# A change to a kernel

A Trainium2 kernel in raw Bass. Each change is traced through the code before it is run; then its result is given, and at the end why.

## The inputs

From the reference program:

~~~python
D_MODEL = 1024
BATCH = 1
SEQ = 512
DEPTH = 1
MEM_TOKENS = 256
D_FF = 2816
NORM_EPS = 1e-6
GDN_HEADS = 4
GDN_HEAD_DIM = 128
GDN_WIDTH = GDN_HEADS * GDN_HEAD_DIM
GDN_CONV = 4
GDN_CHUNK = 64
MOBA_HEADS = 4
MOBA_HEAD_DIM = 64
MOBA_WIDTH = MOBA_HEADS * MOBA_HEAD_DIM
MOBA_BLOCK = 256
MOBA_TOPK = 3
MOBA_Q_BLOCK = 128
MEM_HEADS = 4
MEM_HEAD_DIM = 64
MEM_WIDTH = MEM_HEADS * MEM_HEAD_DIM
D_MIX = GDN_WIDTH + MOBA_WIDTH + MEM_WIDTH
IN_SPLITS = (GDN_WIDTH, GDN_WIDTH, GDN_WIDTH, GDN_WIDTH, GDN_HEADS, GDN_HEADS,
             MOBA_WIDTH, MOBA_WIDTH, MOBA_WIDTH, MEM_WIDTH)
kernel_name = "hymba_gdn_moba_macaron_layer"
_drawn_inputs = setup_inputs
def setup_inputs(seed: int = 0) -> dict:
    key = jax.random.key(seed)
    ks = jax.random.split(key, 24)
    f32 = jnp.float32
    L = DEPTH
    d_in = sum(IN_SPLITS)
    def dense(k, fan_in, fan_out):
        return jax.random.normal(k, (L, fan_in, fan_out), f32) * fan_in ** -0.5
    def gain(k, n):
        return 1.0 + 0.02 * jax.random.normal(k, (L, n), f32)
    dt = jnp.exp(jax.random.uniform(ks[8], (L, GDN_HEADS), f32, math.log(1e-3), math.log(1e-1)))
    return {
        "x": jax.random.normal(ks[0], (BATCH, SEQ, D_MODEL), f32),
        "mem": jax.random.normal(ks[1], (BATCH, MEM_TOKENS, D_MODEL), f32),
        "ffn1_norm": gain(ks[2], D_MODEL),
        "ffn1_w_gate": dense(ks[3], D_MODEL, D_FF),
        "ffn1_w_up": dense(ks[4], D_MODEL, D_FF),
        "ffn1_w_down": dense(ks[5], D_FF, D_MODEL),
        "mix_norm": gain(ks[6], D_MODEL),
        "w_in": dense(ks[7], D_MODEL, d_in),
        "gdn_conv_w": jax.random.normal(ks[9], (L, GDN_CONV, 3 * GDN_WIDTH), f32) * GDN_CONV ** -0.5,
        "gdn_a_log": jnp.log(jax.random.uniform(ks[10], (L, GDN_HEADS), f32, 1.0, 16.0)),
        "gdn_dt_bias": dt + jnp.log(-jnp.expm1(-dt)),
        "gdn_out_norm": gain(ks[11], GDN_HEAD_DIM),
        "moba_q_norm": gain(ks[12], MOBA_HEAD_DIM),
        "moba_k_norm": gain(ks[13], MOBA_HEAD_DIM),
        "mem_norm": gain(ks[14], D_MODEL),
        "w_mem_kv": dense(ks[15], D_MODEL, 2 * MEM_WIDTH),
        "mem_q_norm": gain(ks[16], MEM_HEAD_DIM),
        "mem_k_norm": gain(ks[17], MEM_HEAD_DIM),
        "w_out": dense(ks[18], D_MIX, D_MODEL),
        "ffn2_norm": gain(ks[19], D_MODEL),
        "ffn2_w_gate": dense(ks[20], D_MODEL, D_FF),
        "ffn2_w_up": dense(ks[21], D_MODEL, D_FF),
        "ffn2_w_down": dense(ks[22], D_FF, D_MODEL),
    }
def setup_inputs(seed=0):
    import zlib
    import numpy as np
    out = dict(_drawn_inputs(seed))
    spreads = {}
    factors = {'ffn1_norm': 5.773,
     'mix_norm': 4.022,
     'gdn_out_norm': 20.352,
     'moba_q_norm': 196.241,
     'moba_k_norm': 144.86,
     'mem_norm': 32.981,
     'mem_q_norm': 27.458,
     'mem_k_norm': 33.616,
     'ffn2_norm': 34.517}
    for name, (base, spread) in spreads.items():
        noise = np.random.default_rng([zlib.crc32(name.encode()), seed]).standard_normal(out[name].shape)
        drawn = base * np.exp(spread * noise) if base else spread * noise
        out[name] = __import__('jax').numpy.asarray(drawn.astype(out[name].dtype))
    for name, factor in factors.items():
        out[name] = (out[name] * factor).astype(out[name].dtype)
    return out
~~~

## The kernel

This version passes the check below. Parts that the changes do not touch are left out, as marked.

~~~python
from contextlib import ExitStack
import concourse.bass as bass
from concourse import mybir
F32 = mybir.dt.float32
F32R = mybir.dt.float32r
ALU = mybir.AluOpType
ACT = mybir.ActivationFunctionType
AX = mybir.AxisListType
P = 128
T = 512
NC_ = T // P
D = 1024
# ... lines 13 to 16 left out
H = 4
# ... lines 18 to 23 left out
U_FIRST, U_MEM = 0, 2
PIECES = [0, 2, 4, 6, 8]
NP = len(PIECES) - 1
U_IN = 2 + 3 * FG
U_OUT = U_IN + 12
# ... lines 29 to 32 left out
C_ID, C_UP, C_ONE, C_NEG, C_LEV = 0, P, 2 * P, 3 * P, 4 * P
# ... lines 34 to 37 left out
S_CONV = 4 * KD
S_OG = S_CONV + 12 * 4
# ... lines 40 to 43 left out
def build(nc, stream, x_in, mem_in, ab_in, small_in, const_in, out):
    with ExitStack() as ctx:
# ... lines 46 to 57 left out
        def sem(name):
            return ctx.enter_context(nc.semaphore(name))
        x, _, _ = place("x", [P, KD, T])
        ahi, a_hi0, _ = place("ahi", [P, KD, T], F32R)
        alo, a_lo0, _ = place("alo", [P, KD, T], F32R)
# ... lines 63 to 71 left out
        rtm, _, _ = place("rtm", [P, 3, NC_])
# ... lines 73 to 75 left out
        newt, _, _ = place("stat_newton", [P, 48])
        inv0, _, _ = place("stat_inv", [P, 48])
        rqk, _, _ = place("rqk", [P, 8, NC_])
        ratt, _, _ = place("ratt", [P, 6, NC_, 2])
        rmk, _, _ = place("rmk", [P, 2, MC, 2])
        gain_qk, _, _ = place("gain_qk", [P, 2])
        gates, _, _ = place("gates", [P, 16, 16])
# ... lines 83 to 88 left out
        qkv, _, _ = place("qkv", [P, 12, T])
# ... lines 90 to 93 left out
        mv, _, _ = place("mv", [P, NC_, M])
        ck, _, _ = place("ck", [P, 2, M])
        cv, _, _ = place("cv", [P, MC, M])
        kt, kt_at, _ = place("kt", [P, NC_, H, P])
        pt, pt_at, _ = place("pt", [P, NC_, H, P])
        xt, xt_at, _ = place("xt", [P, NC_, H, P])
# ... lines 100 to 108 left out
        slot = (U_OUT - 1) % RING * 2048 * 4
# ... lines 110 to 115 left out
        ptr = [place("ptr0", [P, NC_, P], at=a_hi0 + 2 * T * 4)[0],
               place("ptr1", [P, NC_, P], at=a_hi0 + 3 * T * 4)[0],
               rbc[:].rearrange("p (c t) -> p c t", c=NC_)]
        rsb, _, nxt = place("rsb", [P, H, P], at=a_lo0)
        vsb, _, nxt = place("vsb", [P, H, P], at=nxt)
        state, _, _ = place("state", [P, 2, H, P], at=nxt)
# ... lines 122 to 136 left out
        x_hi, x_lo, x_sq = (ahi, ahi, ahi2), (alo, alo, alo2), (sqx, sqx, sqx2)
        abt, _, _ = place("abt", [8, T], at=dec_at)
        assert nxt <= top
        psum = [ctx.enter_context(nc.psum_tensor(f"bank{i}", [P, T], F32)) for i in range(8)]
        ident, upper = cst[:, C_ID:C_ID + P], cst[:, C_UP:C_UP + P]
        ones, negmask = cst[:, C_ONE:C_ONE + P], cst[:, C_NEG:C_NEG + P]
        headsel = cst[:, C_SEL:C_SEL + 2]
        def level(l):
            return cst[:, C_LEV + l * P:C_LEV + (l + 1) * P]
        def over_heads(ap):
            return ap.unsqueeze(1).broadcast_to([P, H, P])
        def heads(bank):
            return psum[bank][:, :].rearrange("p (h t) -> p h t", h=H)
        def col(c):
            return small[:, c:c + 1]
        (G_A, G_B, G_NEG, G_EXP, G_LN, G_G, G_EB, G_BETA, G_GC, G_GL, G_GT, G_EG, G_EGL, G_ET,
# ... lines 153 to 158 stand in the diff
            return gates[:, n, :].rearrange("p (h c) -> p h c", h=H)
        def gcol(n, h, c):
            return gates[:, n, h * NC_ + c:h * NC_ + c + 1]
        cst_in, masks_in, small_sem, ab_sem, out_done = (
            sem(n) for n in ("cst_in", "masks_in", "small_sem", "ab_sem", "out_done"))
        mem_sems = [sem(f"mem_in{i}") for i in range(2)]
        w0_in = [sem(f"w0_in{i}") for i in range(NP - 1)]
        half_in = [sem(f"half_in{i}") for i in range(3)]
        warm_ready = sem("warm_ready")
        piece_hi, piece_lo = sem("piece_hi"), sem("piece_lo")
        gain_ready, cv_raw = sem("gain_ready"), sem("cv_raw")
        x_sem = [sem(f"x_in{i}") for i in range(NP)]
        raw_in = [sem(f"raw_in{i}") for i in range(RAW)]
        w_hi, w_lo, w_used = sem("w_hi"), sem("w_lo"), sem("w_used")
        cv_ready = sem("cv_ready")
        dve_chain = sem("dve_chain")
        ab_hi, ab_lo = sem("ab_hi"), sem("ab_lo")
        mem_hi, mem_lo, mem_sq, mem_sum, mem_stat = (
            sem(n) for n in ("mem_hi", "mem_lo", "mem_sq", "mem_sum", "mem_stat"))
        ck_ps, cv_ps, rm_ready = (sem(n) for n in ("ck_ps", "cv_ps", "rm_ready"))
        ck_raw, ck_sq, rmk_ready, ckbc_ps, ck_ready = (
            sem(n) for n in ("ck_raw", "ck_sq", "rmk_ready", "ckbc_ps", "ck_ready"))
        mean_ready, root_ready = sem("mean_ready"), sem("root_ready")
        a_hi, a_lo, sq_ready, stat_done = sem("a_hi"), sem("a_lo"), sem("sq_ready"), sem("stat_done")
        rtm_ready, rbc_ps, r_ready = sem("rtm_ready"), sem("rbc_ps"), sem("r_ready")
        gate_done, gate_scaled, silu_done, up_done = (
            sem(n) for n in ("gate_done", "gate_scaled", "silu_done", "up_done"))
        silu_scaled, h_done, h_hi, h_lo = sem("silu_scaled"), sem("h_done"), sem("h_hi"), sem("h_lo")
        down_done, x_added = sem("down_done"), sem("x_added")
        p_done, p_evac, conv_done, qkv_ready = sem("p_done"), sem("p_evac"), sem("conv_done"), sem("qkv_ready")
        sqk_ready, sqk_used, z_ready = sem("sqk_ready"), sem("sqk_used"), sem("z_ready")
        sqa_ready, sqa_used = sem("sqa_ready"), sem("sqa_used")
        ab_ps, ab_sb, ab_tm = sem("ab_ps"), sem("ab_sb"), sem("ab_tm")
        g_dve, g_act, g_pe = sem("g_dve"), sem("g_act"), sem("g_pe")
        gates_ready, rqk_ready, ratt_ready = sem("gates_ready"), sem("rqk_ready"), sem("ratt_ready")
        prep_ps = [sem(f"prep_ps{i}") for i in range(5)]
        dpre, dexp, eg_ready = sem("dpre"), sem("dexp"), sem("eg_ready")
        kt_ready, bv_ready, qe_ready, at_ready, pt_ready = (
            sem(n) for n in ("kt_ready", "bv_ready", "qe_ready", "at_ready", "pt_ready"))
        mkbc_ps, mk_ready = sem("mkbc_ps"), sem("mk_ready")
        b_ready, bt_ps, xt_ps, xt_sb, y_ps, y_sb, xyx_ps, x_upd = (
            sem(n) for n in ("b_ready", "bt_ps", "xt_ps", "xt_sb", "y_ps", "y_sb", "xyx_ps", "x_upd"))
        sum_ready = sem("sum_ready")
        s_ps, nm_ready, exp_done, pr_ready, pt_ps, pt_sb, pv_done, yb_hi, yb_lo = (
            sem(n) for n in ("s_ps", "nm_ready", "exp_done", "pr_ready", "pt_ps", "pt_sb", "pv_done",
# ... lines 204 to 211 stand in the diff
            return parts[:, s, k * width + c0:k * width + c0 + n]
        LAST = LEVELS - 1
        def n_x(pair, l, j):
            return 2 * (LEVELS * pair + l) + j
        def n_t(pair, l, j):
            return 2 * (LEVELS * pair + l - 1) + j
        def n_y(pair, l, j):
            return 2 * (LAST * pair + l - 1) + j
# ... lines 220 to 225 stand in the diff
        A_PREP, A_LEVEL0, A_LEVEL, A_SCAN = 0, 4, 5, 19
        jobs = [(kind, h, c) for c in range(NC_) for kind in ("moba", "mem") for h in range(H)]
        NJ = len(jobs)
        JC = 2 * H
        block = ctx.enter_context(nc.Block())
        @block.sync
        def _(sp):
            def part(u, c0, c1, done):
                sp.dma_start(raw[:, u % RAW, c0:c1], stream[u:u + 1, :, c0:c1].rearrange("o p n -> (o p) n")
                             ).then_inc(done, 16)
            sp.dma_start(small[:], small_in).then_inc(small_sem, 16)
# ... lines 237 to 244 left out
            sp.wait_ge(w_lo, 1)
# ... lines 246 to 249 left out
            sp.wait_ge(w_lo, 2)
# ... lines 251 to 254 left out
            with sp.Fori(2, UNITS // RAW) as i:
                for s in range(RAW):
                    sp.wait_ge(w_lo, RAW * i + (s + 1 - RAW))
# ... lines 258 to 264 left out
        def _(pool):
            period = RAW * RING
            MIX = U_IN // period * period + period
            MIX_END = (U_OUT + 2) // period * period + period
            def split(u, count):
                pool.wait_ge(w_hi, count + 1)
                nc.gpsimd.tensor_tensor(wlo[:, u % RING, :], raw[:, u % RAW, :],
                                        whi[:, u % RING, :].bitcast(F32), ALU.subtract).then_inc(w_lo, 1)
            nc.gpsimd.memset(warm[:].bitcast(F32), 0.0).then_inc(warm_ready, 1)
            pool.wait_ge(w_lo, EARLY)
# ... lines 275 to 279 left out
            def masks(pair, l):
                for j in range(2):
                    if l == 0:
                        pool.wait_ge(at_ready, 2 * pair + j + 1)
                        if pair == 1:
                            pool.wait_ge(w_used, U_OUT)
# ... lines 286 to 296 left out
            for l in range(LEVELS):
                masks(0, l)
                if l in (3, 5):
                    u = U_OUT + (l - 3) // 2
# ... lines 301 to 303 left out
            for u in range(U_OUT + 2, MIX_END):
# ... lines 305 to 309 left out
        def _(act):
            A = nc.scalar
            def weight_hi(u, count=None, loads=None):
# ... lines 313 to 317 left out
                A.activation(whi[:, u % RING, :], raw[:, u % RAW, :], ACT.Copy).then_inc(w_hi, 1)
# ... lines 319 to 328 left out
            def part_hi(u, c0, c1, landed, count, done):
                act.wait_ge(landed, count)
                A.activation(whi[:, u % RING, c0:c1], raw[:, u % RAW, c0:c1], ACT.Copy).then_inc(done, 1)
            def x_high(stage, gain, d):
                A.activation(x_hi[stage][:, d, :], x[:, d, :], ACT.Copy, scale=col(gain + d)).then_inc(a_hi, 1)
            def x_square(stage, d):
                A.activation(x_sq[stage][:, d, :], x[:, d, :], ACT.Square).then_inc(sq_ready, 1)
# ... lines 336 to 348 left out
            A.activation(gain_qk[:, 0:1], col(S_MQ), ACT.Copy, scale=col(S_MK)).then_inc(gain_ready, 1)
            A.activation(gain_qk[:, 1:2], col(S_CQ), ACT.Copy, scale=col(S_CK)).then_inc(gain_ready, 1)
            for d in range(KD):
                x_square(0, d)
            for i in range(2):
                act.wait_ge(mem_sems[i], 16)
                for k in range(4 * i, 4 * i + 4):
                    A.activation(memhi[:, k, :], memx[:, k, :], ACT.Copy, scale=col(S_GMEM + k)).then_inc(mem_hi, 1)
# ... lines 357 to 361 left out
            A.activation(memsq[:, :, :], memx[:, :, :], ACT.Square).then_inc(mem_sq, 1)
            act.wait_ge(ab_sem, 16)
            A.activation(abhi[:], abr[:], ACT.Copy).then_inc(ab_hi, 1)
# ... lines 365 to 367 left out
            for j in range(2):
                A.activation(ck[:, j, :], psum[4 + j][:, 0:M], ACT.Copy).then_inc(ck_raw, 1)
                A.activation(mksq[:, j, :], psum[4 + j][:, 0:M], ACT.Square).then_inc(ck_sq, 1)
            def ffn_last(f, units):
# ... lines 372 to 377 left out
                for a in range(2):
                    act.wait_ge(h_done, 2 * i + (n0 + a + 1))
                    A.activation(hhi[:, a, :], gbuf[:, a, :], ACT.Copy).then_inc(h_hi, 1)
                for u in units:
                    weight_hi(u)
            def ffn_pair(f, j):
                n0, u0 = 2 * FG * f, U_FFN[f]
                for b in range(2):
# ... lines 386 to 392 left out
                    for a in range(2):
                        act.wait_ge(h_done, 4 * j + (n0 + 2 * b + a + 1))
                        A.activation(hhi[:, 2 * b + a, :], gbuf[:, a, :], ACT.Copy).then_inc(h_hi, 1)
# ... lines 396 to 402 left out
            for n in range(9):
# ... lines 404 to 408 left out
                if n == 8:
                    act.wait_ge(g_dve, 4)
                    A.activation(gate(G_EG, 3), gate(G_GC, 3), ACT.Exp).then_inc(g_act, 1)
# ... lines 412 to 414 left out
                    A.activation(gate(G_LB), gate(G_EB), ACT.Ln).then_inc(g_act, 1)
                for q in (2 * n, 2 * n + 1):
                    if q < 12:
                        act.wait_ge(conv_done, q + 1)
                        A.activation(qkv[:, q, :], cout[:, q % 2, :], ACT.Silu).then_inc(qkv_ready, 1)
                        if q < 8:
# ... lines 421 to 423 left out
                            A.activation(sqk[:, q % 4, :], qkv[:, q, :], ACT.Square).then_inc(sqk_ready, 1)
                    else:
# ... lines 426 to 430 left out
                        A.activation(sqa[:, t % 4, :], src, ACT.Square).then_inc(sqa_ready, 1)
                if n == 5:
                    sqrt(4, 32)
                if n == 6:
                    act.wait_ge(g_dve, 1)
                    A.activation(gate(G_EXP), gate(G_NEG), ACT.Exp).then_inc(g_act, 1)
                    A.activation(gate(G_EB), gate(G_B), ACT.Exp, scale=-1.0).then_inc(g_act, 1)
                    A.activation(rowmax[:], small[:, S_ALOG:S_ALOG + H], ACT.Exp).then_inc(g_act, 1)
                    act.wait_ge(g_dve, 2)
                    A.activation(gate(G_LN), gate(G_EXP), ACT.Ln).then_inc(g_act, 1)
            def prep_decay(c):
# ... lines 442 to 444 left out
                A.activation(heads(g), heads(g), ACT.Exp).then_inc(eg_ready, 1)
            def prep_keys(c):
                act.wait_ge(prep_ps[3], c + 1)
                for h in range(H):
                    A.activation(kt[:, c, h, :], heads(PREP_BANKS[c][1])[:, h, :], ACT.Copy,
                                 scale=gcol(G_ET, h, c)).then_inc(kt_ready, 1)
                act.wait_ge(prep_ps[4], c + 1)
                for h in range(H):
                    A.activation(qkv[:, 8 + h, c * P:(c + 1) * P], heads(PREP_BANKS[c][2])[:, h, :],
                                 ACT.Copy, scale=gcol(G_IRK, h, c)).then_inc(bv_ready, 1)
            def level_copy(pair, l, j):
                t, y = INV_BANKS[pair][j]
                act.wait_ge(xt_ps, n_t(pair, l, j) + 1)
                A.activation(xt[:, 2 * pair + j, :, :], heads(t), ACT.Copy).then_inc(xt_sb, 1)
                if l <= LAST:
                    act.wait_ge(y_ps, n_y(pair, l, j) + 1)
                    A.activation(ysb[pair][:, j, :, :], heads(y), ACT.Copy).then_inc(y_sb, 1)
            def weights_out(a):
                kind, h, c = jobs[a]
                act.wait_ge(nm_ready, a + 1)
                m4 = slice(a % 4, a % 4 + 1)
                rs = rowsum[:, m4]
                if kind == "moba":
                    w = P * (c + 1)
                    A.activation(prob[a % 4][:, 0:w], prob[a % 4][:, 0:w], ACT.Exp, bias=negmax[:, m4],
                                 scale=SLOPES[h], accum_out=rs).then_inc(exp_done, 1)
                else:
                    A.activation(prob[a % 4][:, 0:M], psum[a % 2][:, 0:M], ACT.Exp, bias=negmax[:, m4],
                                 scale=ratt[:, 4 + h // 2, c, h % 2:h % 2 + 1],
                                 accum_out=rs).then_inc(exp_done, 1)
            def attention(s):
                if 2 <= s < NJ + 2:
# ... lines 477 to 479 left out
                    A.activation(ptr[(s - 2) % 3][:, 0:n, :], heads(2)[:, 0:n, :], ACT.Copy).then_inc(pt_sb, 1)
                if s < NJ:
                    weights_out(s)
                if s >= JC + 2 and (s - 2) % JC == 0:
                    c = (s - 2) // JC - 1
                    act.wait_ge(pv_done, JC // 2 * (c + 1))
                    A.activation(ahi[:, 4:8, c * P:(c + 1) * P], heads(3), ACT.Copy).then_inc(yb_hi, 1)
# ... lines 487 to 520 left out
            attention(A_SCAN - 1)
            for a in range(A_SCAN, NJ + 4):
                if a >= A_SCAN + 4 * NC_:
                    attention(a)
                    continue
                c, s = (a - A_SCAN) // 4, (a - A_SCAN) % 4
                if s == 2:
                    act.wait_ge(v_ps, c + 1)
                    if c >= 1:
                        act.wait_ge(o_ps, c)
                    A.activation(vsb[:], heads(5), ACT.Copy).then_inc(v_sb, 1)
                attention(a)
# ... lines 533 to 546 stand in the diff
            weight_hi(U_FFN[1] + 2)
            sqrt(7, NC_)
            with act.Fori(0, FG // 2) as j:
                ffn_pair(1, j)
            ffn_last(1, ())
        @block.vector
        def _(dve):
            V = nc.vector
            links = [0]
            def link(ins):
                links[0] += 1
                ins.then_inc(dve_chain, 1)
                dve.wait_ge(dve_chain, links[0])
            def mean(n, src, dst, scale):
                V.tensor_scalar(dst, src, scale, EPS, ALU.mult, ALU.add).then_inc(mean_ready, 1)
                dve.wait_ge(mean_ready, n + 1)
            def rsqrt(n, width, dst, done):
                m, y, t, i0 = msq_[:, 0:width], root[:, 0:width], newt[:, 0:width], inv0[:, 0:width]
                dve.wait_ge(root_ready, n + 1)
                link(V.reciprocal(i0, y))
                link(V.scalar_tensor_tensor(out=t, in0=m, scalar=-0.5, in1=i0, op0=ALU.mult, op1=ALU.mult))
                link(V.tensor_tensor(t, t, i0, ALU.mult))
                V.scalar_tensor_tensor(out=dst, in0=t, scalar=1.5, in1=i0, op0=ALU.add,
                                       op1=ALU.mult).then_inc(done, 1)
            def x_low(stage, gain, d):
                dve.wait_ge(a_hi, KD * stage + d + 1)
                V.scalar_tensor_tensor(out=x_lo[stage][:, d, :], in0=x[:, d, :], scalar=col(gain + d),
                                       in1=x_hi[stage][:, d, :].bitcast(F32), op0=ALU.mult,
                                       op1=ALU.subtract).then_inc(a_lo, 1)
            def sum_tiles(sq, done):
                link(V.tensor_tensor(sq[:, 0:4, :], sq[:, 0:4, :], sq[:, 4:8, :], ALU.add))
                link(V.tensor_tensor(sq[:, 0:2, :], sq[:, 0:2, :], sq[:, 2:4, :], ALU.add))
                V.tensor_tensor(sq[:, 0, :], sq[:, 0, :], sq[:, 1, :], ALU.add).then_inc(done, 1)
            def x_stat(stage, n):
                dve.wait_ge(sq_ready, KD * (stage + 1))
                sum_tiles(x_sq[stage], sum_ready)
                if stage == 0:
                    mem_low(4, 8)
                    part_lo(2, 0, 1024, piece_hi, NP + 1, piece_lo)
                    part_lo(2, 1024, 2048, w_hi, 3, w_lo)
                dve.wait_ge(stat_done, stage + 1)
                mean(n, psum[STAT_BANKS[stage][0]][:, 0:NC_], msq_[:, 0:NC_], 1.0 / D)
                rsqrt(n, NC_, rtm[:, stage, :], rtm_ready)
# ... lines 590 to 592 left out
                if stage == 0:
                    part_lo(3, 0, 1024, piece_hi, NP + 2, piece_lo)
                    part_lo(3, 1024, 2048, w_hi, 4, w_lo)
# ... lines 596 to 598 left out
            def part_lo(u, c0, c1, split, count, done):
                dve.wait_ge(split, count)
                V.tensor_tensor(wlo[:, u % RING, c0:c1], raw[:, u % RAW, c0:c1],
                                whi[:, u % RING, c0:c1].bitcast(F32), ALU.subtract).then_inc(done, 1)
            def mem_low(k0, k1):
                for k in range(k0, k1):
                    dve.wait_ge(mem_hi, k + 1)
                    V.scalar_tensor_tensor(out=memlo[:, k, :], in0=memx[:, k, :], scalar=col(S_GMEM + k),
                                           in1=memhi[:, k, :].bitcast(F32), op0=ALU.mult,
                                           op1=ALU.subtract).then_inc(mem_lo, 1)
            for i in range(NP):
# ... lines 610 to 612 left out
                else:
                    part_lo(0, 256 * k0, 256 * k1, w_hi, 1, w_lo)
# ... lines 615 to 619 left out
            part_lo(1, 1024, 2048, w_hi, 2, w_lo)
            dve.wait_ge(gain_ready, 2)
            mem_low(0, 4)
            def mem_sums():
                dve.wait_ge(mem_sq, 1)
                link(V.tensor_tensor(memsq[:, 0:4, :], memsq[:, 0:4, :], memsq[:, 4:8, :], ALU.add))
                link(V.tensor_tensor(memsq[:, 0:2, :], memsq[:, 0:2, :], memsq[:, 2:4, :], ALU.add))
                V.tensor_tensor(msum[:, :], memsq[:, 0, :], memsq[:, 1, :], ALU.add).then_inc(mem_sum, 1)
            def mem_norms():
# ... lines 629 to 645 left out
                for j in range(2):
                    V.tensor_tensor(rmk[:, j, :, :], rmk[:, j, :, :],
                                    rmem[:, 0, :].unsqueeze(2).broadcast_to([P, MC, 2]), ALU.mult).then_inc(rmk_ready, 1)
# ... lines 649 to 668 left out
            def ffn_low(n_of, b):
                for a in range(2):
                    dve.wait_ge(h_hi, n_of(a) + 1)
                    V.tensor_tensor(hlo[:, 2 * b + a, :], gbuf[:, a, :], hhi[:, 2 * b + a, :].bitcast(F32),
                                    ALU.subtract).then_inc(h_lo, 1)
            def ffn_add(before, d):
                dve.wait_ge(down_done, before + (d + 1))
                V.scalar_tensor_tensor(out=x[:, d, :], in0=psum[4 + d % 4][:], scalar=0.5, in1=x[:, d, :],
                                       op0=ALU.mult, op1=ALU.add).then_inc(x_added, 1)
            def ffn(f):
# ... lines 679 to 681 left out
                if f == 0:
                    dve.wait_ge(ab_hi, 1)
                    V.tensor_tensor(ablo[:], abr[:], abhi[:].bitcast(F32), ALU.subtract).then_inc(ab_lo, 1)
# ... lines 685 to 711 left out
            def conv(q):
# ... lines 713 to 721 left out
                V.scalar_tensor_tensor(out=o, in0=i[:, 3:3 + T], scalar=col(w + 3), in1=o,
                                       op0=ALU.mult, op1=ALU.add).then_inc(conv_done, 1)
# ... lines 724 to 739 left out
            for c in range(NC_):
                V.scalar_tensor_tensor(out=gate_hc(G_A)[:, :, c], in0=abv[:, c, 0:H], scalar=rtm[:, 1, c:c + 1],
                                       in1=small[:, S_DT:S_DT + H], op0=ALU.mult, op1=ALU.add).then_inc(dve_chain, 1)
# ... lines 743 to 750 left out
            V.tensor_scalar(gate(G_EXP), gate(G_EXP), 1.0, None, ALU.add).then_inc(g_dve, 1)
# ... lines 752 to 764 left out
            V.tensor_tensor(gate(G_GT), gate(G_GL), gate(G_GC), ALU.subtract).then_inc(g_dve, 1)
# ... lines 766 to 772 left out
            rq = rqk[:, 0:H, :].rearrange("p h c -> p (h c)")
# ... lines 774 to 779 left out
            V.tensor_scalar(rq, rq, float(P) ** -0.5, None, ALU.mult).then_inc(gates_ready, 1)
# ... lines 781 to 793 left out
            def prep(c):
# ... lines 795 to 799 left out
                V.tensor_tensor(at_[:, c % 2, :, :], heads(kb), dec[:], ALU.mult).then_inc(at_ready, 1)
                dve.wait_ge(prep_ps[2], c + 1)
                V.tensor_tensor(pt[:, c, :, :], heads(qb), dec[:], ALU.mult).then_inc(pt_ready, 1)
# ... lines 803 to 805 left out
            def level_zero(pair):
                for j in range(2):
                    dve.wait_ge(bt_ps, 2 * pair + j + 1)
                    V.tensor_tensor(xn[pair][:, j, :, :], over_heads(ident), heads(INV_BANKS[pair][j][1]),
                                    ALU.subtract).then_inc(x_upd, 1)
            def level_update(pair, l):
                for j in range(2):
# ... lines 813 to 815 left out
                    V.tensor_tensor(x_j, x_j, heads(INV_BANKS[pair][j][1]), ALU.subtract).then_inc(x_upd, 1)
            def row_max(a):
# ... lines 818 to 820 left out
                if kind == "moba":
# ... lines 822 to 826 left out
                    link(V.tensor_reduce(rowmax[:, m4], prob[a % 4][:, 0:w], AX.X, ALU.max))
                    V.tensor_scalar(negmax[:, m4], rowmax[:, m4], -SLOPES[h], None, ALU.mult).then_inc(nm_ready, 1)
                else:
                    r = ratt[:, 4 + h // 2, c, h % 2:h % 2 + 1]
                    link(V.tensor_reduce(rowmax[:, m4], psum[a % 2][:, 0:M], AX.X, ALU.max))
                    V.tensor_scalar(negmax[:, m4], rowmax[:, m4], r, -1.0, ALU.mult,
                                    ALU.mult).then_inc(nm_ready, 1)
            def attention(s):
# ... lines 835 to 837 left out
                if s < NJ:
                    kind, h, c = jobs[s]
                    w = P * (c + 1) if kind == "moba" else M
                    m4 = slice(s % 4, s % 4 + 1)
                    dve.wait_ge(exp_done, s + 1)
                    link(V.reciprocal(rowinv[:, m4], rowsum[:, m4]))
                    V.tensor_scalar(prob[s % 4][:, 0:w], prob[s % 4][:, 0:w], rowinv[:, m4], None,
                                    ALU.mult).then_inc(pr_ready, 1)
                if s >= JC + 3 and (s - 3) % JC == 0:
                    c = (s - 3) // JC - 1
                    dve.wait_ge(yb_hi, c + 1)
                    V.tensor_tensor(alo[:, 4:8, c * P:(c + 1) * P], heads(3),
                                    ahi[:, 4:8, c * P:(c + 1) * P].bitcast(F32), ALU.subtract).then_inc(yb_lo, 1)
# ... lines 851 to 860 left out
            for h in range(H):
                for t0, s in ((0, SCALE / SLOPES[h]), (4, SCALE)):
                    r = ratt[:, t0 + h // 2, :, h % 2]
                    link(V.tensor_scalar(r, r, s, None, ALU.mult))
# ... lines 865 to 889 left out
            for a in range(A_SCAN, NJ + 4):
                if a >= A_SCAN + 4 * NC_:
# ... lines 892 to 894 left out
                if s == 1 and c >= 1:
# ... lines 896 to 898 left out
                    for h in range(H):
                        V.scalar_tensor_tensor(out=rsb[:, h, :], in0=heads(4)[:, h, :], scalar=gcol(G_SR, h, c),
                                               in1=qkv[:, 8 + h, c * P:(c + 1) * P], op0=ALU.mult,
                                               op1=ALU.add).then_inc(r_sb, 1)
                if s == 3 and c < NC_ - 1:
                    dve.wait_ge(kv_ps, c + 1)
                    if c == 0:
                        V.tensor_copy(state[:, 1, :, :], heads(7)).then_inc(s_upd, 4)
                    else:
                        dve.wait_ge(s_upd, 4 * c)
                        for h in range(H):
                            V.scalar_tensor_tensor(out=state[:, (c + 1) % 2, h, :], in0=state[:, c % 2, h, :],
# ... lines 911 to 942 stand in the diff
            x_stat(2, 7)
            ffn(1)
            for d in range(KD):
                ffn_add(KD * (2 * FG - 1), d)
        @block.tensor
        def _(pe):
            E = nc.tensor
            def split_product(dst, w, act_, n, last, flip=False, used=0):
                terms = ((w[0], act_[0]), (w[0], act_[1]), (w[1], act_[0]))
                if flip:
                    terms = tuple((b, a) for a, b in terms)
                for i, (a, b) in enumerate(terms):
                    ins = E.matmul(dst, a, b, start=(n == 0 and i == 0), stop=(n == last and i == 2))
                    if used and i == 0:
                        ins.then_inc(w_used, int(used))
                return ins
            def wparts(u, k, c0, n, width):
                return wslice(whi, u, k, c0, n, width), wslice(wlo, u, k, c0, n, width)
            def x_stats(stage):
                pe.wait_ge(sum_ready, stage + 1)
                for c in range(NC_):
                    i = E.matmul(psum[STAT_BANKS[stage][0]][:, c:c + 1], x_sq[stage][:, 0, c * P:(c + 1) * P], ones[:, 0:1],
# ... lines 965 to 968 left out
            def spread(bank, c0, column):
                return E.matmul(psum[bank][:, c0:c0 + P], column, ident, start=True, stop=True)
            def spread_pair(bank, c0, two, used=False):
                for e in range(2):
                    i = E.matmul(psum[bank][e * DH:(e + 1) * DH, c0:c0 + P], two[:, e:e + 1].broadcast_to([P, DH]),
                                 ident, start=True, stop=True)
                    if used and e == 0:
                        i.then_inc(w_used, 1)
                return i
            def x_spread(stage):
                pe.wait_ge(rtm_ready, stage + 1)
                for c in range(NC_):
                    i = spread(STAT_BANKS[stage][1], c * P, rtm[:, stage, c:c + 1].broadcast_to([P, P]))
                i.then_inc(rbc_ps, 1)
            def mem_keys():
                for k in range(KD):
# ... lines 985 to 988 left out
                    if k == 4:
                        pe.wait_ge(w_lo, U_MEM + 1)
                    pe.wait_ge(mem_lo, k + 1)
                    for j in range(2):
                        i = split_product(psum[4 + j][:, 0:M], wparts(U_MEM, k, j * P, P, 256),
                                          (memhi[:, k, :], memlo[:, k, :]), k, KD - 1, used=j == 0 and k == 0)
                        if k == KD - 1:
                            i.then_inc(ck_ps, 1)
            def mem_values():
                pe.wait_ge(mean_ready, 1)
                pe.wait_ge(r_ready, 1)
                for k in range(KD):
                    if k == 0:
                        pe.wait_ge(piece_lo, NP + 2)
                    if k == 4:
                        pe.wait_ge(w_lo, U_MEM + 2)
                    for c in range(MC):
                        i = split_product(psum[6 + c][:, 0:M], wparts(U_MEM + 1, k, 0, M, 256),
                                          (memhi[:, k, c * P:(c + 1) * P], memlo[:, k, c * P:(c + 1) * P]),
                                          k, KD - 1, flip=True, used=c == 0 and k == 0)
                        if k == KD - 1:
                            i.then_inc(cv_ps, 1)
            def mem_stats():
                pe.wait_ge(mem_sum, 1)
                pe.wait_ge(ck_sq, 2)
                for c in range(MC):
                    E.matmul(psum[7][:, c:c + 1], msum[:, c * P:(c + 1) * P], ones[:, 0:1], start=True, stop=True)
                for j in range(2):
                    for c in range(MC):
                        n = 4 + 2 * (j * MC + c)
                        i = E.matmul(psum[7][:, n:n + 2], mksq[:, j, c * P:(c + 1) * P], headsel,
# ... lines 1020 to 1028 left out
            def up_tile(u, a, bank, done, free=None, used=False, stage=0):
                if free is not None:
                    pe.wait_ge(*free)
                for k in range(KD):
                    i = split_product(psum[bank][:], wparts(u, k, a * P, P, 256),
                                      (x_hi[stage][:, k, :], x_lo[stage][:, k, :]), k, KD - 1, used=used and k == 0)
                return i.then_inc(done, 1)
            def down(u, b, free):
                for d in range(KD):
                    if d >= 4:
                        pe.wait_ge(x_added, free + (d - 3))
                    for k in range(2):
                        i = split_product(psum[4 + d % 4][:], wparts(u, k, d * P, P, D),
                                          (hhi[:, 2 * b + k, :], hlo[:, 2 * b + k, :]), k, 1,
                                          used=d == 0 and k == 0)
                    i.then_inc(down_done, 1)
            def first_pair(u, bank, done):
                for k in range(KD):
                    if u == U_FIRST:
# ... lines 1048 to 1050 left out
                        if k == PIECES[NP - 1]:
                            pe.wait_ge(w_lo, 1)
# ... lines 1053 to 1055 left out
                    elif k == 4:
                        pe.wait_ge(w_lo, 2)
                    for a in range(2):
                        i = split_product(psum[bank + a][:], wparts(u, k, a * P, P, 256),
                                          (ahi[:, k, :], alo[:, k, :]), k, KD - 1,
                                          used=u > U_FIRST and k == 0 and a == 0)
                        if k == KD - 1:
                            i.then_inc(done, 1)
            def ffn(f, stage):
                n0, u0, d0 = 2 * FG * f, U_FFN[f], KD * FG * f
                if f == 0:
                    pe.wait_ge(warm_ready, 1)
                    for _ in range(28):
                        E.matmul(psum[7][:], warm[:, 0:P], warm[:], start=True, stop=True)
                    first_pair(U_FIRST, 0, gate_done)
                    first_pair(U_FIRST + 1, 2, up_done)
                    pe.wait_ge(cst_in, 32)
                    x_stats(0)
                    mem_keys()
                    mem_values()
                else:
                    pe.wait_ge(w_lo, u0 + 1)
                    for k in range(KD):
                        pe.wait_ge(a_lo, KD * stage + k + 1)
                        i = split_product(psum[0][:], wparts(u0, k, 0, P, 256),
                                          (x_hi[stage][:, k, :], x_lo[stage][:, k, :]), k, KD - 1,
                                          used=k == 0)
                    i.then_inc(gate_done, 1)
                    up_tile(u0, 1, 1, gate_done, stage=stage)
                    pe.wait_ge(w_lo, u0 + 2)
                    x_stats(stage)
                    up_tile(u0 + 1, 0, 2, up_done, stage=stage)
                    x_spread(stage)
                    up_tile(u0 + 1, 1, 3, up_done, stage=stage)
                with pe.Fori(0, FG // 2) as j:
                    for b in range(2):
                        v = u0 + 2 + 3 * b
                        pe.wait_ge(w_lo, 6 * j + (v + 1))
                        for a in range(2):
                            up_tile(v, a, a, gate_done, (gate_scaled, 4 * j + (n0 + 2 * b + a + 1)), a == 0, stage)
                        pe.wait_ge(w_lo, 6 * j + (v + 2))
# ... lines 1097 to 1099 left out
                        pe.wait_ge(w_lo, 6 * j + (v + 3))
# ... lines 1101 to 1107 left out
                pe.wait_ge(w_lo, u0 + 3 * FG)
# ... lines 1109 to 1112 left out
            def in_tile(q, n, a):
                if q >= 4:
                    pe.wait_ge(p_evac, q - 3 if q < 19 else q - 2)
                up_tile(U_IN + n, a, in_bank(q), p_done, used=n >= 2 and a == 0)
            def mv_tile(c):
                q = 18 + c
                pe.wait_ge(p_evac, q - 3 if q < 19 else q - 2)
                for k in range(KD):
                    i = split_product(psum[in_bank(q)][:, 0:M], wparts(U_IN + 9, k, 0, M, 256),
                                      (ahi[:, k, c * P:(c + 1) * P], alo[:, k, c * P:(c + 1) * P]),
                                      k, KD - 1, flip=True, used=c == 0 and k == 0)
                i.then_inc(p_done, 1)
            def att_stats(t):
# ... lines 1126 to 1128 left out
                for c in range(NC_):
                    m = 2 * (t * NC_ + c)
                    i = E.matmul(psum[7][:, m:m + 2], sqa[:, t % 4, c * P:(c + 1) * P], headsel,
                                 start=True, stop=True)
                i.then_inc(sqa_used, 1)
            for n in range(9):
                pe.wait_ge(w_lo, U_IN + n + 1)
                if n == 0:
                    for k in range(KD):
                        pe.wait_ge(a_lo, KD + k + 1)
                        i = split_product(psum[0][:], wparts(U_IN, k, 0, P, 256), (ahi[:, k, :], alo[:, k, :]),
                                          k, KD - 1, used=k == 0)
# ... lines 1141 to 1151 left out
                if 2 <= n < 6:
                    for t in (2 * n - 4, 2 * n - 3):
                        pe.wait_ge(sqk_ready, t + 1)
                        for c in range(NC_):
                            m = t * NC_ + c
                            i = E.matmul(psum[7][:, m:m + 1], sqk[:, t % 4, c * P:(c + 1) * P], ones[:, 0:1],
                                         start=True, stop=True)
                        i.then_inc(sqk_used, 1)
                if n == 5:
                    pe.wait_ge(ab_lo, 1)
                    for k in range(KD):
                        i = split_product(psum[6][0:8, :], (abhi[:, k, :], ablo[:, k, :]),
# ... lines 1164 to 1171 left out
                if n == 7:
                    pe.wait_ge(g_dve, 3)
                    E.matmul(psum[6][:, 64:80], upper, gates[:, G_G, :], start=True, stop=True)
                    E.matmul(psum[6][:, 80:96], ones, gates[:, G_G, :], start=True, stop=True).then_inc(g_pe, 1)
# ... lines 1176 to 1191 left out
            def prep(c):
                cs = slice(c * P, (c + 1) * P)
# ... lines 1194 to 1204 left out
            def prep_turn(c):
                cs = slice(c * P, (c + 1) * P)
# ... lines 1207 to 1248 left out
            def scores(a):
# ... lines 1250 to 1255 left out
                cs = slice(c * P, (c + 1) * P)
# ... lines 1257 to 1294 left out
            pe.wait_ge(w_lo, U_IN + 10)
# ... lines 1296 to 1306 left out
            for l in range(1, LEVELS):
                level_first(0, l)
                if l <= 4:
                    n = 10 + (l - 1) // 2
                    pe.wait_ge(w_lo, U_IN + n + 1)
# ... lines 1312 to 1324 left out
            for t in range(2):
                for c in range(NC_):
                    i = spread_pair(MK_BANKS[t], c * P, ratt[:, 2 + t, c, :], used=t == 0 and c == 0)
# ... lines 1328 to 1353 left out
            for a in range(A_SCAN, NJ + 4):
                if a >= A_SCAN + 4 * NC_:
# ... lines 1356 to 1359 left out
                cs = slice(c * P, (c + 1) * P)
                if s == 0 and c >= 1:
                    pe.wait_ge(s_upd, 4 * c)
                    for h in range(H):
                        i = E.matmul(heads(4)[:, h, :], qkv[:, 4 + h, cs], state[:, c % 2, h, :],
                                     start=True, stop=True)
                    i.then_inc(ks_ps, 1)
                if s == 1:
                    if c >= 1:
                        pe.wait_ge(r_sb, 4 * c)
                    for h in range(H):
                        rhs = rsb[:, h, :] if c >= 1 else qkv[:, 8 + h, cs]
                        i = E.matmul(heads(5)[:, h, :], xt[:, c, h, :], rhs, start=True, stop=True)
                    i.then_inc(v_ps, 1)
                if s == 2:
                    pe.wait_ge(v_sb, c + 1)
                    if c < NC_ - 1:
                        for h in range(H):
# ... lines 1378 to 1426 stand in the diff
    i = np.arange(P)
    c = np.zeros((P, C_N), np.float32)
    c[:, C_ID:C_ID + P] = np.eye(P)
    c[:, C_UP:C_UP + P] = i[:, None] <= i[None, :]
    c[:, C_ONE:C_ONE + P] = 1.0
    c[:, C_NEG:C_NEG + P] = np.where(i[:, None] <= i[None, :], 0.0, -1e30)
    for l in range(LEVELS):
        s = 1 << l
        same = (i[:, None] // (2 * s)) == (i[None, :] // (2 * s))
        c[:, C_LEV + l * P:C_LEV + (l + 1) * P] = same & (i[:, None] % (2 * s) < s) & (i[None, :] % (2 * s) >= s)
    rel = np.arange(T)[None, :] - (T - P) - i[:, None]
# ... lines 1438 to 1443 left out
def kernel(**inputs):
# ... lines 1445 to 1464 left out
    small = np.concatenate(
# ... lines 1466 to 1468 left out
        + [np.broadcast_to(a[n], (P, H)) for n in ("gdn_a_log", "gdn_dt_bias")], axis=1)
# ... lines 1470 to 1484 left out
~~~

## The check

Each version is built for the chip and then run in the instruction-level simulator with its race detector on. The run must end, and the outputs must be finite and agree with the reference within bounds. A version can fail by a data race, a semaphore race, a deadlock, NaN or inf, wrong values, a read of memory that it has not written, or a refusal by the build. The simulator fills memory that was never written with NaN and refuses most reads of bytes that still belong to an earlier tile. The race detector takes semaphore waits and drains, with what follows from them, as order. Queue order serves between TensorE's matmuls and transposes, except in the row-tile case below; on another engine it does not order a compute instruction's write after an earlier compute instruction's read, whatever the distance. It also counts as data races, when nothing orders them, two engines on one PSUM bank and 32-partition quadrant, reads included; two matmuls from different row tiles of one tiling mode into one bank and quadrant; and two Pool instructions in which different Q7 cores both read or both write the same 16 partitions, the cores being counted from each operand's start partition. A wait on an engine's compute instruction covers its earlier compute instructions. Most reads of SBUF or PSUM bytes last written under another tensor's name are refused, padding included.

## Change 1, to the kernel above

~~~diff
--- before.py
+++ after.py
@@ -153,6 +153,7 @@
          G_RKB, G_SR) = range(16)
         G_GK = G_LN
         G_IRK, G_LB = G_NEG, G_EXP
+        G_OSQ = G_EXP
         def gate(n, m=1):
             return gates[:, n:n + m, :]
         def gate_hc(n):
@@ -204,8 +205,8 @@
                              "yb_hi", "yb_lo"))
         ks_ps, r_sb, v_ps, v_sb, o_ps, o_sb, kv_ps, s_upd = (
             sem(n) for n in ("ks_ps", "r_sb", "v_ps", "v_sb", "o_ps", "o_sb", "kv_ps", "s_upd"))
-        o_stat, ro_ready, obc_ps, y_tm, y_hi, y_lo = (
-            sem(n) for n in ("o_stat", "ro_ready", "obc_ps", "y_tm", "y_hi", "y_lo"))
+        o_stat, on_ready, ot_ps, y_tm, y_hi, y_lo = (
+            sem(n) for n in ("o_stat", "on_ready", "ot_ps", "y_tm", "y_hi", "y_lo"))
         wo_ps, xo_added = sem("wo_ps"), sem("xo_added")
         def wslice(parts, u, k, c0, n, width):
             s = u % RING
@@ -220,6 +221,7 @@
         STAT_BANKS = [(6, 7), (4, 5), (4, 5)]
         PREP_BANKS = [(3, 4, 5, 6), (3, 4, 5, 6), (7, 2, 1, 0), (7, 4, 5, 6)]
         MK_BANKS = (3, 6)
+        OUT_BANK = (4, 5, 6, 7, 0, 1, 2, 3)
         INV_BANKS = [((3, 4), (5, 6)), ((4, 5), (6, 7))]
         def in_bank(q):
             return q % 4 if q < 16 else (q - 16) % 3
@@ -533,14 +535,18 @@
                 if s == 3:
                     act.wait_ge(o_ps, c + 1)
                     A.activation(qkv[:, 0:H, c * P:(c + 1) * P], heads(6), ACT.Copy).then_inc(o_sb, 1)
-                    A.activation(qkv[:, H:2 * H, c * P:(c + 1) * P], heads(6), ACT.Square).then_inc(o_sb, 1)
+                    for h in range(H):
+                        i = A.activation(qkv[:, H + h, c * P:(c + 1) * P], heads(6)[:, h, :], ACT.Square,
+                                         accum_out=gcol(G_OSQ, h, c))
+                    i.then_inc(o_stat, 1)
             weight_hi(U_OUT + 2)
             sqrt(6, 16)
-            for h in range(H):
-                act.wait_ge(y_tm, h + 1)
-                if h == 0:
+            for c in range(NC_):
+                cs = slice(c * P, (c + 1) * P)
+                act.wait_ge(y_tm, c + 1)
+                if c == 0:
                     act.wait_ge(pv_done, NJ // 2)
-                A.activation(ahi[:, h, :], qkv[:, 8 + h, :], ACT.Copy).then_inc(y_hi, 1)
+                A.activation(ahi[:, 0:H, cs], qkv[:, 8:8 + H, cs], ACT.Copy).then_inc(y_hi, 1)
             weight_hi(U_OUT + 3)
             weight_hi(U_OUT + 4)
             x_parts(2, S_G2, lambda d: act.wait_ge(xo_added, d + 1), U_OUT + 5)
@@ -911,32 +917,37 @@
                                                    scalar=gcol(G_EGL, h, c), in1=heads(7)[:, h, :],
                                                    op0=ALU.mult, op1=ALU.add).then_inc(s_upd, 1)
                 attention(a)
-            dve.wait_ge(o_stat, 1)
             link(V.tensor_tensor(inv0[:, 0:16], rq, rq, ALU.mult))
-            link(V.scalar_tensor_tensor(out=newt[:, 0:16], in0=psum[0][:, 0:16], scalar=1.0 / P, in1=inv0[:, 0:16],
+            dve.wait_ge(o_stat, NC_)
+            link(V.scalar_tensor_tensor(out=newt[:, 0:16], in0=gate(G_OSQ), scalar=1.0 / P, in1=inv0[:, 0:16],
                                         op0=ALU.mult, op1=ALU.mult))
             mean(6, newt[:, 0:16], msq_[:, 0:16], 1.0)
             rsqrt(6, 16, gates[:, G_A, :], dve_chain)
             links[0] += 1
             dve.wait_ge(dve_chain, links[0])
-            V.tensor_tensor(gates[:, G_B, :], gates[:, G_A, :], rq, ALU.mult).then_inc(ro_ready, 1)
+            link(V.tensor_tensor(gates[:, G_B, :], gates[:, G_A, :], rq, ALU.mult))
+            dve.wait_ge(o_sb, NC_)
+            for c in range(NC_):
+                o = qkv[:, 0:H, c * P:(c + 1) * P]
+                ro = gate_hc(G_B)[:, :, c].unsqueeze(2).broadcast_to([P, H, P])
+                V.tensor_tensor(o, o, ro, ALU.mult).then_inc(on_ready, 1)
             dve.wait_ge(z_ready, H)
-            for h in range(H):
-                yv = qkv[:, 8 + h, :]
-                dve.wait_ge(obc_ps, h + 1)
-                link(V.scalar_tensor_tensor(out=yv, in0=psum[h][:], scalar=col(S_OG), in1=qkv[:, h, :],
-                                            op0=ALU.mult, op1=ALU.mult))
-                V.tensor_tensor(yv, yv, z[:, h, :], ALU.mult).then_inc(y_tm, 1)
-                if h >= 1:
-                    dve.wait_ge(y_hi, h)
-                    V.tensor_tensor(alo[:, h - 1, :], qkv[:, 7 + h, :], ahi[:, h - 1, :].bitcast(F32),
-                                    ALU.subtract).then_inc(y_lo, 1)
-            dve.wait_ge(y_hi, H)
-            V.tensor_tensor(alo[:, H - 1, :], qkv[:, 11, :], ahi[:, H - 1, :].bitcast(F32),
-                            ALU.subtract).then_inc(y_lo, 1)
+            def y_low(c):
+                cs = slice(c * P, (c + 1) * P)
+                dve.wait_ge(y_hi, c + 1)
+                V.tensor_tensor(alo[:, 0:H, cs], qkv[:, 8:8 + H, cs], ahi[:, 0:H, cs].bitcast(F32),
+                                ALU.subtract).then_inc(y_lo, 1)
+            for c in range(NC_):
+                cs = slice(c * P, (c + 1) * P)
+                dve.wait_ge(ot_ps, c + 1)
+                V.scalar_tensor_tensor(out=qkv[:, 8:8 + H, cs], in0=heads(c), scalar=col(S_OG), in1=z[:, :, cs],
+                                       op0=ALU.mult, op1=ALU.mult).then_inc(y_tm, 1)
+                if c >= 1:
+                    y_low(c - 1)
+            y_low(NC_ - 1)
             for d in range(KD):
                 dve.wait_ge(wo_ps, d + 1)
-                V.tensor_tensor(x[:, d, :], x[:, d, :], psum[4 + d % 4][:], ALU.add).then_inc(xo_added, 1)
+                V.tensor_tensor(x[:, d, :], x[:, d, :], psum[OUT_BANK[d]][:], ALU.add).then_inc(xo_added, 1)
                 if d >= 1:
                     x_low(2, S_G2, d - 1)
             x_low(2, S_G2, KD - 1)
@@ -1378,49 +1389,49 @@
                             i = E.matmul(heads(7)[:, h, :], kt[:, c, h, :], vsb[:, h, :], start=True, stop=True)
                         i.then_inc(kv_ps, 1)
                     if c >= 1:
-                        pe.wait_ge(o_sb, 2 * c)
+                        pe.wait_ge(o_sb, c)
+                        pe.wait_ge(o_stat, c)
                     for h in range(H):
                         if c >= 1:
-                            E.matmul(heads(6)[:, h, :], state[:, c % 2, h, :], qkv[:, h, cs], start=True,
+                            E.matmul(heads(6)[:, h, :], qkv[:, h, cs], state[:, c % 2, h, :], start=True,
                                      stop=False)
-                        i = E.matmul(heads(6)[:, h, :], vsb[:, h, :], pt[:, c, h, :], start=(c == 0), stop=True)
+                        i = E.matmul(heads(6)[:, h, :], pt[:, c, h, :], vsb[:, h, :], start=(c == 0), stop=True)
                     i.then_inc(o_ps, 1)
-            pe.wait_ge(o_sb, 8)
-            for h in range(H):
-                for c in range(NC_):
-                    m = h * NC_ + c
-                    i = E.matmul(psum[0][:, m:m + 1], qkv[:, H + h, c * P:(c + 1) * P], ones[:, 0:1],
-                                 start=True, stop=True)
-            i.then_inc(o_stat, 1)
             order = [4, 5, 6, 7, 0, 1, 2, 3]
-            def out_terms(d, ks, used=0):
+            def out_terms(d, ks, used=0, used_all=0):
                 for k in ks:
-                    terms = split_product(psum[4 + d % 4][:], wparts(U_OUT + d // 2, k, (d % 2) * P, P, 256),
+                    terms = split_product(psum[OUT_BANK[d]][:], wparts(U_OUT + d // 2, k, (d % 2) * P, P, 256),
                                           (ahi[:, k, :], alo[:, k, :]), order.index(k), KD - 1,
-                                          used=used if k == order[0] else 0)
+                                          used=used_all or (used if k == order[0] else 0))
                 return terms
             pe.wait_ge(w_lo, U_OUT + 2)
             pe.wait_ge(yb_lo, NC_)
-            for d in range(2):
+            def turn_out(c):
+                pe.wait_ge(on_ready, c + 1)
+                for h in range(H):
+                    i = E.transpose(heads(c)[:, h, :], qkv[:, h, c * P:(c + 1) * P], ident)
+                i.then_inc(ot_ps, 1)
+            for d in range(4):
                 out_terms(d, order[:4])
-            pe.wait_ge(ro_ready, 1)
-            for h in range(H):
-                for c in range(NC_):
-                    i = spread(h, c * P, gcol(G_B, h, c).broadcast_to([P, P]))
-                i.then_inc(obc_ps, 1)
-            for d in range(2, 4):
-                out_terms(d, order[:4])
-            for k in order[4:]:
-                pe.wait_ge(y_lo, k + 1)
-                for d in range(4):
-                    i = out_terms(d, [k])
-                    if k == order[-1]:
-                        i.then_inc(wo_ps, 1)
+                if d >= 1:
+                    turn_out(d - 1)
+            turn_out(NC_ - 1)
+            pe.wait_ge(w_lo, U_OUT + 3)
+            pe.wait_ge(y_tm, 1)
+            out_terms(4, order[:4])
+            pe.wait_ge(y_lo, NC_)
+            for d in range(4):
+                out_terms(d, order[4:]).then_inc(wo_ps, 1)
             for d in range(4, KD):
-                if d % 2 == 0:
+                if d == 6:
                     pe.wait_ge(w_lo, U_OUT + d // 2 + 1)
-                pe.wait_ge(xo_added, d - 3)
-                out_terms(d, order, used={4: 2, 6: 1}.get(d, 0)).then_inc(wo_ps, 1)
+                pe.wait_ge(y_tm, d - 3)
+                if d == 4:
+                    i = out_terms(d, order[4:5], used_all=2)
+                    i = out_terms(d, order[5:])
+                else:
+                    i = out_terms(d, order, used={6: 1}.get(d, 0))
+                i.then_inc(wo_ps, 1)
             ffn(1, 2)
 def constants():
     import numpy as np
~~~

### Trace

1. The diff in order.
- `G_OSQ = G_EXP`: another name for gates row 3.
- Semaphores `ro_ready`, `obc_ps` become `on_ready`, `ot_ps`.
- `OUT_BANK = (4,5,6,7,0,1,2,3)`: the output projection spreads over eight banks instead of 4 to 7.
- ScalarE scan: `o_sb` rises once per chunk. Four Squares with `accum_out` write gates row 3, the last one raising `o_stat`.
- ScalarE tail: `y_hi` per chunk, on `ahi[:, 0:H, cs]`.
- VectorE tail: statistic from gates, `qkv[:, 0:H]` scaled in place, y from `heads(c)`, `y_low(c)`, adds from `psum[OUT_BANK[d]]`.
- TensorE scan: operands swapped for bank 6; waits on `o_sb` and `o_stat`.
- TensorE tail: transposes into banks 0 to 3, d=4 begun early, waits on `xo_added` removed, then `ffn(1, 2)`.

2. Swapped scan matmuls. `E.matmul(heads(6)[:, h, :], qkv[:, h, cs], state[...])` gives q.T @ state, which is [token, dv]. `pt` as stationary with `vsb` moving is also [token, dv]. For c=0 only the second runs, with `start=True`. For c=1..3, `start` sits on the first and the second accumulates. The transposed layout is consistent.

3. Bank 6 reuse. The ScalarE Copy and four Squares read it. At c=1 TensorE waits `o_sb` 1 and `o_stat` 1; at c=3 it waits 3 and 3. The last Square carries `o_stat`, which covers the earlier three. Closed by `pe.wait_ge(o_stat, c)`.

4. Statistic. Each Square sums over dv for head h in column `h * NC_ + c`, matching `rq`, laid out "p (h c)". Row 3 was last G_LB. Its visible write is the Ln before prep, and the writes here wait on `o_ps`, which follows VectorE work of prep through TensorE's waits. VectorE waits `o_stat` NC_=4. `gate(G_OSQ)` is [P,1,16] beside [P,16] operands: same element count, legal as access patterns; whether the builder objects to the rank is not shown. Some doubt stays.

5. In-place scaling. `dve.wait_ge(o_sb, NC_)` orders ScalarE's writes of `qkv[:, 0:H]`. `link` orders G_B before its use. `on_ready` reaches 4. The broadcast [P,H,P] multiplies each token's row by its head's factor, and the row is now the partition, so this is right.

6. Transposes. The turn for chunk c reads `qkv[:, h, c*P:...]` after `on_ready` c+1 and writes `heads(c)`. Are banks 0 to 3 free? VectorE waited every `exp_done` before the tail, so banks 0 and 1 are read out. Bank 2 was emptied under `pt_sb`, whose TensorE wait falls in left-out lines. Bank 3 is covered by `pe.wait_ge(yb_lo, NC_)`. The output is [dv, token], and `col(S_OG)` is per dv partition, so the gain applies correctly.

7. Banks 4 to 7 for d=0..3. Bank 4's last VectorE read is under `r_sb` 12, bank 5's last ScalarE read under `v_sb` 4. Bank 6 is first written at d=2, after `turn_out(0)` waited on `on_ready`, which follows `o_stat` 4 and `o_sb` 4. Bank 7's last `s_upd` reader is earlier on VectorE than `on_ready`. Closed.

8. y path. The stt writes `qkv[:, 8:12, cs]` with `y_tm`; ScalarE waits `y_tm` c+1 and writes `ahi`. `y_low(c)` waits `y_hi` c+1. alo rows 0 to 3 overlay `rsb`, `vsb` and `state`: 2048 + 2048 + 4096 bytes, four rows of 2048. Their TensorE reads precede `ot_ps`. TensorE waits `y_lo` 4 before reading rows 0 to 3. Closed.

9. Weights. `w_lo` U_OUT+3 needs `weight_hi(U_OUT + 2)`, which precedes the `y_hi` loop on ScalarE. `w_used` gets 2 at d=4's k=0 product, after d=0..3 have finished, and 1 at d=6: the same total, and no earlier in meaning. No deadlock appears.

10. d=4 early. `pe.wait_ge(y_tm, 1)` frees bank 0. d=5, 6, 7 wait `y_tm` 2, 3, 4 for banks 1, 2, 3. The `xo_added` waits are gone; within the projection every d has its own bank, so none is rewritten there.

11. What writes those banks next, after d=7? `ffn(1, 2)` takes the else branch: `pe.wait_ge(w_lo, u0 + 1)`, then for k=0 `pe.wait_ge(a_lo, KD * stage + k + 1)`, that is a_lo >= 17, then a product into `psum[0][:]` with start. Bank 0 is `OUT_BANK[4]`, holding d=4's result for VectorE to add. Does a_lo 17 imply that add?

12. The VectorE loop by hand: d=0 waits `wo_ps` 1 and adds bank 4. d=1 adds bank 5, then `x_low(2, S_G2, 0)` raises a_lo to 17 (stages 0 and 1 gave 8 each). d=2 adds bank 6, then a_lo 18. d=3 adds bank 7, then a_lo 19. d=4 reads bank 0, then a_lo 20. So a_lo 17 is reached three adds before the bank 0 read, and k=0, 1, 2 may all write bank 0 before or during it.

13. Could another wait on TensorE's path close it? `w_lo` u0+1 comes from `weight_hi(U_OUT + 4)`, placed on ScalarE before `x_parts`, and so before any wait there on `xo_added`. The else branch is printed in full and has no `xo_added` wait. The removed line `pe.wait_ge(xo_added, d - 3)` reached only 4 at d=7, and the old banks were 4 to 7, so `psum[0]` did not meet a pending add. Queue order on TensorE says nothing about VectorE's read. Nothing orders the read after `wo_ps` 5 against the write after a_lo 17.

14. The other banks of this ffn. `up_tile(u0, 1, 1, ...)` follows k=7's a_lo 24, after all eight adds, so banks 1, 2, 3 are safe. Stat banks 4 and 5 also come later. Only bank 0 is exposed.

15. Weighing. The bank 0 conflict exists on every schedule: TensorE writing `psum[0]` for ffn2's first gate tile against VectorE's d=4 add reading it. It is a missing order and a same-bank access by two engines; the Trainium skill's PSUM page asks that PSUM be guarded per bank and quadrant. Lost data may follow, but the race is met first. The rank mismatch in step 4 is a smaller, uncertain build risk. The forecast is a data race.

Verdict before the run: it fails with a data race (chance of passing: 5 in 100).

### Result

The version failed with a data race.

~~~text
PsumBankConflict: PSUM bank conflict (core 0): PE WRITE(bank0) and the earlier DVE READ(bank0) both use PSUM bank 0, partitions 0-31, and nothing orders them: the earlier instruction is DVE instruction #625 and engine PE is only synchronized with DVE instructions through #620.
Prior Instruction I-2270 : DVE TensorTensor wait:S[wo_ps]>=5 out=[dt.float32@x_49_set+2048:[[4096, 128], [1, 512]]] in=[dt.float32@x_49_set+2048:[[4096, 128], [1, 512]], dt.float32@bank0_set:[[512, 128], [1, 512]]] op=AluOpType.add  update:S[xo_added]++1
Current Instruction I-5134 :  PE Matmult wait:S[a_lo]>=17 out=[dt.float32@bank0_set:[[512, 128], [1, 512]]] in=[dt.float32r@ahi2_119_set:[[4096, 128], [1, 512]], dt.float32r@whi_53_set:[[6144, 128], [1, 128]]] start_tensor_calc=True stop_tensor_calc=False tile_size=(128, 128) tile_position=(0, 0)  update:S[w_used]++1
~~~

## Trying a fix

Steps 11 to 13 found this. PE's Matmult, waiting `a_lo`>=17, is ffn2's first product into bank 0; DVE #625 is the d=4 add at `wo_ps`>=5, while PE knows DVE through #620. TensorE needs `xo_added` 5 before `ffn(1, 2)`; later adds' banks are already covered.

~~~diff
--- before.py
+++ after.py
@@ -1433,4 +1433,5 @@
                     i = out_terms(d, order, used={6: 1}.get(d, 0))
                 i.then_inc(wo_ps, 1)
+            pe.wait_ge(xo_added, OUT_BANK.index(0) + 1)
             ffn(1, 2)
 def constants():
~~~

`OUT_BANK.index(0) + 1` is 5, and the fifth `xo_added` comes from the d=4 add, so every ffn2 product into bank 0 follows that read. The add needs only `wo_ps` 5 and `x_low` steps fed by ScalarE, all independent of ffn2's products, so no deadlock should arise. Banks 1 to 5 stay behind `a_lo` 24. The remaining risk is a hidden fault in left-out overlays or in the changed rounding; it looks small. Chance of passing: 88 in 100.

The patched version passed the check.

The run confirms that the patched version passes the simulator check; it was not run on a chip. The wait cures the fault: it asks for exactly the fifth `xo_added`, the bank 0 add, and all eight output banks stay in use. It holds ffn2's k=0, 1 and 2 products back until the d=4 add has read bank 0, which any product into that bank must follow. `OUT_BANK.index(0) + 1` also follows a reordering of the banks.

## Why change 1 failed

The check's text decides: two engines in one PSUM bank and quadrant need an order, reads included. Before the change the adds used banks 4 to 7. VectorE's last read of bank 0 was the h=0 product before `y_tm`, which TensorE's `y_lo` waits covered.

The Trainium skill's PSUM page says such an overlap corrupts reads. On a chip the result could be wrong whenever TensorE gets ahead; this was not run.

The trace in hindsight. The forecast was right, and by the true cause. Steps 11 to 13 decided it, and they hold: the next writer of bank 0, the `a_lo` count against the order of the adds, and the search for another wait. The patched version keeps the mixed-rank operand of steps 4 and 15, so that doubt about the build is settled: it is accepted. Step 6 rested on left-out lines for the `pt_sb` wait on bank 2, where the patched version shows no conflict. Step 13 rested on the left-out value of `U_FFN[1]`; there the message settles it, since it names the instruction through which TensorE was synchronized with VectorE, and the add comes later.

To carry over. When outputs are spread over more PSUM banks and the reuse waits are dropped, follow each new bank to its next writer in the following phase, and count whether a wait there, or an earlier one on the writer's engine, puts the write after the last read of that bank.
